# A change to a kernel

A Trainium2 kernel in raw Bass. Each change is traced through the code before it is run; then its result is given, and at the end why.

## The inputs

From the reference program:

~~~python
D_MODEL = 1024
BATCH = 1
SEQ = 512
DEPTH = 1
DEC_BATCH = 8
DEC_SEQ = 1
PAST_LEN = 4096
PAGE_SIZE = 128
MIX_WIDTH = D_MODEL
GM_WIDTH = MIX_WIDTH // 2
CV_WIDTH = MIX_WIDTH - GM_WIDTH
GM_HEADS = 4
GM_HEAD_DIM = GM_WIDTH // GM_HEADS
CHUNK = 128
CV_GROUPS = 4
CONV_WIDTH = 31
IN_COLS = 2 * GM_WIDTH + 2 * CV_WIDTH
N_MEM = 256
XA_HEADS = 4
XA_HEAD_DIM = D_MODEL // XA_HEADS
N_GROUPS = 4
EXPERTS_PER_GROUP = 8
TOP_K_IN_GROUP = 2
EXPERT_FF = D_MODEL // 4
EPS = 1e-6
kernel_name = "hymba_gmlp_conformer_memxattn_hmoe_step"
~~~

The reference program's inputs, by name, type and shape:

~~~text
x_prompt: float32 [1, 512, 1024]
x_sample: float32 [8, 1, 1024]
mem_prompt: float32 [1, 256, 1024]
cache_conv: float32 [1, 8, 30, 512]
cache_mem_k: float32 [1, 8, 256, 4, 256]
cache_mem_v: float32 [1, 8, 256, 4, 256]
norm_mix_g: float32 [1, 1024]
w_in: float32 [1, 1024, 2048]
gm_ln_g: float32 [1, 4, 128]
gm_ln_b: float32 [1, 4, 128]
gm_ws: float32 [1, 4, 128, 128]
gm_bs: float32 [1, 4, 128]
conv_w: float32 [1, 31, 512]
conv_b: float32 [1, 512]
cv_ln_g: float32 [1, 512]
cv_ln_b: float32 [1, 512]
w_out: float32 [1, 1024, 1024]
norm_mem_g: float32 [1, 1024]
norm_xa_g: float32 [1, 1024]
xa_wq: float32 [1, 1024, 1024]
xa_wk: float32 [1, 1024, 1024]
xa_wv: float32 [1, 1024, 1024]
xa_wo: float32 [1, 1024, 1024]
norm_ffn_g: float32 [1, 1024]
router_g: float32 [1, 1024, 4]
router_g_b: float32 [1, 4]
router_e: float32 [1, 1024, 4, 8]
router_e_b: float32 [1, 4, 8]
exp_w1: float32 [1, 4, 8, 1024, 256]
exp_w3: float32 [1, 4, 8, 1024, 256]
exp_w2: float32 [1, 4, 8, 256, 1024]
final_norm_g: float32 [1024]
~~~

## The kernel

This version passes the check below. Parts that the changes do not touch are left out, as marked.

~~~python
from contextlib import ExitStack
import numpy as np
import concourse.bass as bass
from concourse import mybir
F32 = mybir.dt.float32
F32R = mybir.dt.float32r
I32 = mybir.dt.int32
ALU = mybir.AluOpType
ACT = mybir.ActivationFunctionType
AX_X = mybir.AxisListType.X
P = 128
D = 1024
KT_D = D // P
SEQ = 512
NS = 8
T = SEQ + NS
HT = T // 2
R = NS * 4
TILES = [(0, P), (P, P), (2 * P, P), (3 * P, P), (SEQ, NS)]
NT = len(TILES)
GM = 512
HEADS = 4
TAPS = 31
# ... lines 24 to 30 left out
FF = 256
EPS = 1e-6
CHUNK = 2048
SLOT_BYTES = 4 * CHUNK
RAW = 4
BAND = 32
CAP = P // 2
# ... lines 38 to 49 stand in the diff
LIST = BAND
assert COLS <= LIST
RING = 7
ROWS = 4
ROUTE_BY_PE = {"first_pos": 1, "count": 2, "rank": 3, "block": 4, "starts": 5, "place": 6, "ids": 7, "of_slot": 8}
ROUTE_BY_DVE = {"first_hot": 2, "less": 3, "at_place": 4, "at_rank": 5, "over": 6}
TURNS = MORE_ITEMS // 4
EXPERT_BYTES = 3 * SLOT_BYTES
# ... lines 58 to 66 left out
SPREAD = 8
TURNED = [SPREAD - 1 if (q + n // 2) % 2 else 0 for q, r in enumerate(ALL_ROUNDS) for n in range(len(r))]
WHOLE = [p for p in range(EXPERTS) if CAPS[p] == P]
MASK = [TURNED[p] + (P // 2 if p in WHOLE[1::2] else 0) for p in range(EXPERTS)]
# ... lines 71 to 77 stand in the diff
    out, at = [], 0
    while at < len(values):
        n, step = 1, values[at + 1] - values[at] if at + 1 < len(values) else 0
# ... lines 81 to 89 left out
LOGIT_HALVES = [(0, 2 * P), (2 * P, T - 2 * P)]
LOGIT_BAND = P // 2
W_IN_COLS = [1024, 1536, 1280, 1792, 512, 768, 0, 256]
STREAM = ([("x", 0), ("x", 1)] + [("w_in", i) for i in range(8)] + [("mem", 0)]
# ... lines 94 to 101 left out
HOME = [HOMES.get(key, c % RAW) for c, key in enumerate(STREAM)]
BEFORE = [next((b for b in range(c - 1, -1, -1) if HOME[b] == HOME[c]), None) for c in range(len(STREAM))]
AT = {key: c for c, key in enumerate(STREAM)}
WEIGHTS = [key for key in STREAM if key[0][0] == "w"]
# ... lines 106 to 129 left out
    kind, i = WEIGHTS[n]
    if kind in ("wk", "wv"):
        return MM_AT[(kind, i // 2)] + 1
    return MM_AT[("wo", 2 * i + 1, 1) if kind == "wo" else (kind, 2 * i + 1)] + 1
def trunk_kernel(nc, a, outs):
    (y_prompt, y_sample, conv_prompt, conv_sample, gmv_prompt, gmv_sample, mem_k_out, mem_v_out) = outs
# ... lines 136 to 138 left out
    with ExitStack() as ctx:
        def sem(name):
            return ctx.enter_context(nc.semaphore(name))
        base = (nc.sbuf_base + 63) // 64 * 64
# ... lines 143 to 148 left out
        def at(name, shape, dt, offset):
            return nc.alloc_sbuf_tensor_at(name, shape, dt, offset=offset)
        def sb(name, shape, dt=F32):
            return at(name, shape, dt, room(4 * int(np.prod(shape[1:]))))
# ... lines 153 to 202 left out
        ids = sb("ids", [P, COLS], I32)
        gids = sb("gids", [P, COLS], I32)
        of_slot = sb("of_slot", [P, 2, COLS])
        now = sb("now", [P, 2, 2])
        g_idx = sb("g_idx", [P, 2], I32)
        s_idx = sb("s_idx", [P, 2], I32)
# ... lines 209 to 212 left out
        free_at = sb("free_at", [P, TURNS, 2], I32)
        tok_ss = sb("tok_ss", [P, NT])
        diag = at("diag", [P, NT, P], F32, z_at)
        band = sb("band", [P, BAND])
        two_rows = sb("two_rows", [P, NS, NS])
# ... lines 218 to 223 stand in the diff
        cHf = at("cHf", [P, 8, T], F32, ch_at)
        cLf = at("cLf", [P, 8, T], F32, cl_at)
        dw = [at(f"dw{i}", [P, 2, PE_TAPS, BAND], F32, o) for i, o in enumerate((extra_at, v_at))]
        conv_sq = at("conv_sq", [P, 4, T], F32, ch_at + 4 * ROW)
        xs_rows = at("xs_rows", [NS, D], F32, cl_at)
# ... lines 229 to 249 left out
        x2 = at("x2", [P, NT, D], F32, xh_at)
        fin_g = at("fin_g", [P, D], F32, xh_at + 4 * NT * D)
# ... lines 252 to 313 left out
        zone = [raw_at[0] + EXPERT_BYTES * i for i in range(5)]
# ... lines 315 to 319 left out
        w13 = [at(f"w13_{i}", [P, 2, KT_D, FF], F32, o) for i, o in enumerate(w13_at)]
        w2s = [at(f"w2_{i}", [P, 2, D], F32, o) for i, o in enumerate(w2_at)]
        row_hot = at("row_hot", [P, 2, NT, P], F32R, zone[3] + 2 * SLOT_BYTES)
        hot_col = at("hot_col", [P, 2, NT, LIST], F32, s_at)
        hot_no = at("hot_no", [P, 2, NT, LIST], F32R, s_at + 1280)
        hot_two = at("hot_two", [P, 2, NT, 2, LIST], F32, s_at + 2560)
        first_hot = at("first_hot", [P, NT, 2, CAP], F32R, s_at + 2560)
# ... lines 327 to 332 stand in the diff
        yr = [at(f"yr{i}", [P, 2, D], F32, zone[0] + SLOT_BYTES * i) for i in range(NT)]
        yo = [at(f"yo{i}", [P, D], F32, zone[4] + 4096 * i) for i in range(NT - 1)]
        sq_junk = at("sq_junk", [P, D], F32, zone[4] + 4096 * NT)
        PART = D // NS
        N_PARTS = NS * NS
        yr_s, yo_s, fin_gs, sq_junk_s = (at(name, [P, PART], F32, zone[4] + 4096 * (NT - 1) + 512 * i)
                                         for i, name in enumerate(("yr_s", "yo_s", "fin_gs", "sq_junk_s")))
        ps = [ctx.enter_context(nc.psum_tensor(f"ps{i}", [P, 2, 512], F32)) for i in range(4)]
        mm = ps[0:2]
        tv = [ps[2][:, b, :] for b in range(2)]
        ta = [ps[3][:, b, :] for b in range(2)]
# ... lines 344 to 399 left out
        route_made = sem("route_made")
# ... lines 401 to 422 left out
        rs_made = sem("rs_made")
        xe_zero = sem("xe_zero")
# ... lines 425 to 432 stand in the diff
        xv_ready = sem("xv_ready")
        hid_ready = sem("hid_ready")
        gate_ready = sem("gate_ready")
# ... lines 436 to 439 left out
        y_done = sem("y_done")
        y_half = sem("y_half")
        y_ready = sem("y_ready")
        y_stored = [sem(f"y_stored{i}") for i in range(ROWS)]
        pool_waits = sem("pool_waits")
        sp_waits = sem("sp_waits")
        yr_in = [sem(f"yr_in{i}") for i in range(NT)]
        rows_back = sem("rows_back")
        y_sum = sem("y_sum")
        y_total = sem("y_total")
        y_sq = sem("y_sq")
        y_ms = sem("y_ms")
        y_root = sem("y_root")
        y_out = sem("y_out")
        y_saved = sem("y_saved")
        fg_in = sem("fg_in")
# ... lines 456 to 461 left out
        def block_read(eng, n):
            kind, i = WEIGHTS[n]
            if kind in ("wk", "wv") and i % 2 == 0:
                eng.wait_ge(kv_half, (2 if kind == "wv" else 0) + i // 2 + 1)
            else:
                eng.wait_ge(mm_ready, mm_after(n))
        def raw_in(eng, key):
            c = AT[key]
            loads = sum(int(STREAM[i][0] != "x" and STREAM[i] != ("w_in", 0)) for i in range(c + 1) if HOME[i] == HOME[c])
            eng.wait_ge(landed[HOME[c]], 16 * loads)
            return raw[HOME[c]]
        def x_row(eng, j):
# ... lines 474 to 476 left out
            eng.wait_ge(x_landed[j], 16)
            return raw[HOME[AT[("x", j // 2)]]][:, (j % 2) * D:(j % 2 + 1) * D]
# ... lines 479 to 486 stand in the diff
        block = ctx.enter_context(nc.Block())
        @block.sync
        def _(sp):
            def load(c):
                kind, i = STREAM[c]
# ... lines 492 to 565 left out
            def wait(s, value):
                sp.wait_ge(s, value)
                sp.sem_inc(sp_waits, 1)
            def load_half(s, e, h):
                dst = w13[s][:].rearrange("p w k f -> p w (k f)")
                src = (w1, w3)[h]
                sp.dma_start(dst[:, h:h + 1, :], src[bass.ds(e, 1)].rearrange("o p f -> p o f")).then_inc(w13_in[h][s], 16)
# ... lines 573 to 575 left out
            def load_down(s, e):
                sp.dma_start(w2s[s][:].rearrange("p k d -> p (k d)").rearrange("p (o f) -> p o f", o=1),
                             w2[bass.ds(e, 1)].rearrange("o p f -> p o f")).then_inc(w2_in[s], 16)
# ... lines 579 to 599 left out
            load_down(4, 4)
            sp.wait_ge(xe_landed[0], 16)
            load_gate_up(5, 5)
# ... lines 603 to 610 stand in the diff
                        sp.wait_ge(free, q + 1)
                        for p, e in zip(coming, which):
                            load_half(p % RING, e, h)
                        if q == 0 and h == 0:
                            sp.wait_ge(route_by_pe, ROUTE_BY_PE["of_slot"])
                            load_down(5, 5)
                    sp.wait_ge(y_done, q + 1)
                    for p, e in zip(coming, which):
                        load_down(p % RING, e)
            sp.wait_ge(route_made, 4)
            sp.wait_ge(pass_ready, 1)
            loops_n = sp.value_load(more[0:1, 0:1], min_val=1, max_val=TURNS)
            with sp.Fori(0, loops_n) as it:
                for r in range(2):
                    which = [expert_at(it * 4 + (FIXED + 2 * r + n)) for n in range(2)]
                    rounds = sp.value_load(free_at[0:1, bass.ds(it, 1), r:r + 1].rearrange("p t o -> p (t o)"),
                                           min_val=1, max_val=PAIRS + 2 * TURNS)
# ... lines 628 to 654 stand in the diff
            sp.wait_ge(y_saved, 16 * (NT + 1))
            sp.wait_ge(out_stored, 16)
# ... lines 657 to 661 left out
        def _(act):
            act.dma_start(cols[:], a["columns"]).then_inc(params_in, 16)
# ... lines 664 to 675 left out
            def square(k, n0):
                if n0 + k >= 2:
                    act.wait_ge(sq_added, n0 + k - 1)
                act.activation(zt[k % 2][:], xT[:, k, :], ACT.Square).then_inc(sq_ready, 1)
# ... lines 680 to 859 left out
            act.dma_start(gk[:], a["norm_ffn_g"][0].rearrange("(p k) -> p k", k=KT_D)).then_inc(r_in, 16)
            act.dma_start(r_bias[:, 0:NG], a["router_g_b"][0:1, :].broadcast_to([P, NG])).then_inc(r_in, 16)
# ... lines 862 to 874 left out
            act.activation(rs5[:], rs5[:], ACT.Sqrt).then_inc(rs_root, 1)
            for j, (t0, n) in enumerate(TILES):
# ... lines 877 to 879 left out
                for b in range(2):
                    src = take(f"t{j}{b}")
                    act.activation(x2[0:n, j, 512 * b:512 * b + 512], src[0:n, :], ACT.Copy).then_inc(ta_used, 1)
                act.wait_ge(ta_used, TA_AT[f"t{j}1"] + 1)
# ... lines 884 to 893 stand in the diff
            def silu_of(q, j, rs, old=True):
                act.wait_ge(gate_ready, q + 1)
                if old:
# ... lines 897 to 930 stand in the diff
        def _(dve):
            own_n = [0]
            def link(ins):
                own_n[0] += 1
                ins.then_inc(own, 1)
                dve.wait_ge(own, own_n[0])
# ... lines 937 to 1407 left out
            for i in range(2):
                slot_b = slot_f[:, 0, i, :].rearrange("p (t o) -> p t o", o=1).broadcast_to([P, NT, P])
                dve.tensor_tensor(row_hot[:, i], row_n.broadcast_to([P, NT, P]), slot_b, ALU.is_equal).then_inc(hot_ready, 1)
# ... lines 1411 to 1422 left out
            dve.tensor_copy(order[0:1, 0:EXPERTS], mm[0][0:1, 1, EXPERTS:2 * EXPERTS]).then_inc(order_ready, 1)
            dve.wait_ge(route_by_pe, ROUTE_BY_PE["ids"])
            listed = mm[1][:, 0, P:P + COLS]
            link(dve.tensor_scalar(empty[:], listed, 0.0, float(NOBODY), ALU.is_equal, ALU.mult))
# ... lines 1427 to 1438 stand in the diff
            items = count_to[0:1, 0:OVER].rearrange("p (m o) -> p m o", o=1).broadcast_to([1, OVER, EXPERTS])
            ends_b = through[0:1].rearrange("p (o e) -> p o e", o=1).broadcast_to([1, OVER, EXPERTS])
# ... lines 1441 to 1443 left out
            total = through[0:1, EXPERTS - 1:EXPERTS]
# ... lines 1445 to 1448 left out
            def gate_of(q, j, rs, old=True):
                dve.wait_ge(silu_ready, q + 1)
                dve.wait_ge(hid_ready, q + 1)
                if old:
                    dve.wait_ge(at_done, q)
                dve.scalar_tensor_tensor(gated[:], ta[1][:, 0:FF], rs, silu[:], ALU.mult, ALU.mult).then_inc(gated_ready, 1)
            def act_columns_out(q, old=True):
                dve.wait_ge(at_done, q + 1)
                if old:
                    dve.wait_ge(y_done, q)
                dve.tensor_copy(aT[:], ta[0][:, 0:2 * P].rearrange("p (k t) -> p k t", k=2)).then_inc(at_ready, 1)
            def rows_out(q, i, weight):
                for b in range(2):
# ... lines 1462 to 1508 stand in the diff
            def open_tv(name):
                assert TV_ORDER[tv_n[0]] == name, (name, TV_ORDER[tv_n[0]])
# ... lines 1511 to 1592 left out
            for m in range(2, 16):
# ... lines 1594 to 1600 left out
                if m >= 12:
                    if m == 12:
                        pe.wait_ge(z_act, 8)
                    for j in ((0, 1), (2, 3), (4,), ())[m - 12]:
                        t0, n = TILES[j]
# ... lines 1606 to 1609 left out
            def mem_turned(i):
                slot = raw_in(pe, ("mem", 0))
                out = open_tv(f"mem{i}")
                for kk in range(2):
                    for t in range(2):
                        c = t * D + (2 * i + kk) * P
# ... lines 1616 to 1622 stand in the diff
                    for c in range(4):
                        last = pe.matmul(out[r // 2][c * BAND:(c + 1) * BAND, r % 2, :], dw[c // 2][rows, c % 2, k - V_TAPS, :],
                                         glu[rows, c, k:k + SEQ], start=k == V_TAPS, stop=k == TAPS - 1)
# ... lines 1626 to 1629 left out
                pe.wait_ge(glu_ready, 4)
                pe.wait_ge(dw_ready, 4)
# ... lines 1632 to 1638 stand in the diff
                for r in range(4):
                    rows = slice(r * BAND, (r + 1) * BAND)
                    for c in range(4):
# ... lines 1642 to 1648 stand in the diff
                pe.wait_ge(convs_done, 4)
                o = open_tv("cs")
# ... lines 1651 to 1884 left out
            pe.matmul(mm[1][:, 1, EXPERTS:2 * EXPERTS], over_b, through_of[:], start=True, stop=True).then_inc(route_by_pe, 1)
# ... lines 1886 to 1899 left out
            def slot_lists():
                pe.wait_ge(rs_hot_ready, 2)
                listed(ta[0], lambda n, i, j: hot_two[0:n, i, j].rearrange("p w c -> p (w c)"), lambda x: x.bitcast(F32))
            def gathered_columns(i, gathers):
                pe.wait_ge(xe_landed[i], 16 * gathers)
                rows = xe[i][:].rearrange("s (p k) -> s k p", k=KT_D)
# ... lines 1906 to 1914 stand in the diff
                for h, ready in enumerate((gate_ready, hid_ready)):
                    for s, count in loads:
                        pe.wait_ge(w13_in[h][s], count * 16)
# ... lines 1918 to 1924 stand in the diff
                        between()
            def act_columns(q, old=True):
                pe.wait_ge(gated_ready, q + 1)
                if old:
                    pe.wait_ge(at_ready, q)
                rows = gated[:].rearrange("s (p k) -> s k p", k=2)
                for k in range(2):
                    last = turn(ta[0][:, k * P:(k + 1) * P], rows[:, k, :])
                last.then_inc(at_done, 1)
            def down(q, loads, old=True):
                pe.wait_ge(at_ready, q + 1)
                if old:
                    pe.wait_ge(y_ready, q * 2)
                for s, count in loads:
                    pe.wait_ge(w2_in[s], count * 16)
                cap = P // len(loads)
                for b in range(2):
                    c = slice(512 * b, 512 * b + 512)
                    for k in range(2):
                        for n, (s, _) in enumerate(loads):
                            half = slice(n * cap, (n + 1) * cap)
                            last = pe.matmul(mm[1][half, b, :], aT[:, k, half], w2s[s][:, k, c], start=k == 0, stop=k == 1)
                    last.then_inc((y_half, y_done)[b], 1)
            def slots_of(q):
                return [(p % RING, p // RING + 1) for p in ROUNDS[q]]
            kept_busy(ta[1][:, 0:P], 6)
# ... lines 1951 to 1979 stand in the diff
        def _(pool):
            def wait(s, value):
                pool.wait_ge(s, value)
                pool.sem_inc(pool_waits, 1)
            pool.memset(ident[:], 0.0).then_inc(pool_made, 1)
            pool.wait_ge(pool_made, 1)
            pool.affine_select(out=ident[:], in_=ident[:], compare_op=ALU.not_equal, fill=1.0, base=0,
                               pattern=[[-1, P]], channel_multiplier=1).then_inc(pool_made, 1)
            pool.memset(upper[:], 1.0).then_inc(pool_made, 1)
            pool.wait_ge(pool_made, 3)
            pool.affine_select(out=upper[:], in_=upper[:], compare_op=ALU.is_gt, fill=0.0, base=0,
                               pattern=[[1, P]], channel_multiplier=-1).then_inc(pool_made, 1)
            pool.memset(two_rows[:], 0.0).then_inc(pool_made, 1)
            pool.memset(same_token[:], 1.0).then_inc(pool_made, 1)
            pool.wait_ge(pool_made, 6)
            for i in range(2):
                pool.wait_ge(pool_made, 6 + 2 * i)
                pool.affine_select(out=two_rows[:], in_=two_rows[:], compare_op=ALU.not_equal, fill=1.0, base=-NS * i,
                                   pattern=[[-2 * NS, NS], [-1, NS]], channel_multiplier=1).then_inc(pool_made, 1)
                pool.affine_select(out=same_token[:], in_=same_token[:], compare_op=ALU.is_ge, fill=0.0, base=(NS - 1) * i,
                                   pattern=[[NS * (2 * i - 1), NS], [0, NS]], channel_multiplier=1 - 2 * i).then_inc(pool_made, 1)
            pool.wait_ge(consts_in, 16 * 6)
            pool.affine_select(out=wsT[:], in_=wsT[:], compare_op=ALU.is_ge, fill=0.0, base=0,
                               pattern=[[0, HEADS], [1, P]], channel_multiplier=-1).then_inc(masked, 1)
# ... lines 2004 to 2013 left out
            for h in range(HEADS):
# ... lines 2015 to 2019 left out
                pool.dma_start(qb[h % 2][:], q_rows[h:h + 1].broadcast_to([P, NS, XH_DIM])).then_inc(qb_in[h % 2], 16)
# ... lines 2021 to 2025 left out
            pool.iota(prio[:], pattern=[[-1, 8]], base=8, channel_multiplier=0,
                      allow_small_or_imprecise_dtypes=True).then_inc(route_made, 1)
            for row, values in ((rank_row, [BY_RANK.index(p) for p in range(EXPERTS)]),
                                (first_row, [FIRST[p] + CAPS[p] - OVER_FIRST + (MASK[p] << MASK_AT) for p in BY_RANK]),
                                (cap_row, [CAPS[p] for p in BY_RANK]), (place_cap, CAPS)):
# ... lines 2031 to 2037 stand in the diff
                pool.memset(key_row[:, e:e + 1], -float((e + 1) * STATIC_KEY))
            pool.iota(key_row[:, STATIC:], pattern=[[-1, EXPERTS - STATIC]], base=EXPERTS - STATIC - 1, channel_multiplier=0,
                      allow_small_or_imprecise_dtypes=True)
            pool.iota(token_no[:], pattern=[[P, NT]], base=-NO_TOKEN, channel_multiplier=1,
                      allow_small_or_imprecise_dtypes=True)
            pool.iota(part_no[:], pattern=[[0, 1]], base=0, channel_multiplier=1,
                      allow_small_or_imprecise_dtypes=True).then_inc(route_made, 1)
            pool.iota(ident_no[:], pattern=[[1, 2], [2 * P, NT]], base=1, channel_multiplier=2,
                      allow_small_or_imprecise_dtypes=True).then_inc(route_made, 1)
            for b in range(P // BAND):
                pool.iota(row_to[:, b * BAND:(b + 1) * BAND].rearrange("p (g r) -> p g r", g=SPREAD),
                          pattern=[[1, SPREAD], [SPREAD, BAND // SPREAD]], base=b * BAND, channel_multiplier=0,
                          allow_small_or_imprecise_dtypes=True)
            pool.iota(count_to[:], pattern=[[1, LIST]], base=0, channel_multiplier=0,
                      allow_small_or_imprecise_dtypes=True).then_inc(route_made, 1)
            add_squares(1, 7)
            pool.wait_ge(tv_ready, TV_AT["r2"] + 1)
            pool.memset(xe[0][:], 0.0).then_inc(xe_zero, 1)
            pool.memset(xe[1][:], 0.0).then_inc(xe_zero, 1)
            def gather(i, index):
                pool.indirect_dma_start(out=xe[i][:], out_offset=None, in_=x_rows,
                                        in_offset=bass.IndirectOffsetOnAxis(ap=index, axis=0),
                                        bounds_check=T - 1, oob_is_err=False).then_inc(xe_landed[i], 16)
            def scatter(i, index):
                pool.indirect_dma_start(out=y_rows, out_offset=bass.IndirectOffsetOnAxis(ap=index, axis=0),
                                        in_=xe[i][:], in_offset=None, bounds_check=2 * T - 1,
                                        oob_is_err=False).then_inc(y_stored[i], 16)
# ... lines 2065 to 2068 left out
            gather(0, first_gids[:])
            pool.wait_ge(gids_ready, 2)
            gather(1, gids[:, 1:2])
            pool.wait_ge(pass_ready, 1)
# ... lines 2073 to 2105 stand in the diff
        ("conv_sample", (1, NS, PAST, GM)), ("gmv_prompt", (1, 1, P, GM)), ("gmv_sample", (1, NS, 1, GM)),
        ("mem_k_prompt", (1, 1, MEM, HEADS, XH_DIM)), ("mem_v_prompt", (1, 1, MEM, HEADS, XH_DIM))]
def laid_out(inputs):
# ... lines 2109 to 2111 left out
        if kind in ("wk", "wv"):
# ... lines 2113 to 2139 left out
        "final_g_parts": np.tile(inputs["final_norm_g"].reshape(NS, D // NS), (NS, 1)),
# ... lines 2141 to 2156 left out
~~~

## The check

Each version is built for the chip and then run in the instruction-level simulator with its race detector on. The run must end, and the outputs must be finite and agree with the reference within bounds. A version can fail by a data race, a semaphore race, a deadlock, NaN or inf, wrong values, a read of memory that it has not written, or a refusal by the build. The simulator fills memory that was never written with NaN and refuses most reads of bytes that still belong to an earlier tile.

## Change 1, to the kernel above

~~~diff
--- before.py
+++ after.py
@@ -38,12 +38,15 @@
 SINGLES = 4
 STATIC = 7
 ROUNDS = []
-for kind in "PPPPSPPPSQSPQS":
+for kind in "PPPPSPPPSQSQSP":
     p = ROUNDS[-1][-1] + 1 if ROUNDS else 0
     ROUNDS.append(tuple(range(p, p + {"S": 1, "P": 2, "Q": 4}[kind])))
 PAIRS = len(ROUNDS)
 FIXED = 28
-assert ROUNDS[-1][-1] + 1 == FIXED and PAIRS % 2 == 0
+assert ROUNDS[-1][-1] + 1 == FIXED
+LATE = PAIRS - 1
+LATE_PLACES = ROUNDS[LATE]
+LOOP_J = (LATE % 2, (LATE + 1) % 2)
 OVER = 2 * T // CAP
 MORE_ITEMS = EXPERTS - FIXED + OVER
 COLS = PAIRS + MORE_ITEMS // 2 + 2
@@ -71,7 +74,11 @@
 MASK_AT = 13
 assert max(MASK) < P and P * 2 ** 6 == 1 << MASK_AT
 ROUND_OF = {p: q for q, r in enumerate(ROUNDS) for p in r}
-FREE_AT = [max(ROUND_OF[FIXED + 2 * r + n - RING] for n in range(2)) + 1 for r in range(2)]
+BEFORE_LOOP = LATE_PLACES[0]
+LOOP_SLOTS = [(BEFORE_LOOP + n) % RING for n in range(4)]
+LATE_SLOTS = [(BEFORE_LOOP + 4 + n) % RING for n in range(2)]
+assert len(LATE_PLACES) == 2
+FREE_AT = [max(ROUND_OF[BEFORE_LOOP + 2 * r + n - RING] for n in range(2)) + 1 for r in range(3)]
 OVER_BLOCK = 2 * len(ALL_ROUNDS)
 STEP_LIMIT = 1 << 15
 def runs_of(values):
@@ -218,6 +225,7 @@
         same_token = sb("same_token", [NS * NS, NS, NS])
         cs = sb("cs", [P, 4, NS])
         fin_ss = sb("fin_ss", [P, NT])
+        late_no = sb("late_no", [P, 1])
         first_gids = sb("first_gids", [P, 1], I32)
         first_no = sb("first_no", [P, NT, 2], F32R)
         token_no = sb("token_no", [P, NT])
@@ -327,6 +335,11 @@
         run_sum = at("run_sum", [P, NT - 1, EXPERTS], F32, ch_at + 6912)
         xe = [at(f"xe{i}", [P, D], F32, o) for i, o in enumerate((rstd_at, z_at, glu_at, glu_at + 4096))]
         xeT = [at(f"xeT{i}", [P, KT_D, P], F32, ch_at + 4096 * i) for i in range(2)]
+        xeT.append(at("xeT2", [P, KT_D, P], F32, zone[4]))
+        token_row = at("token_row", [P, T], F32, zone[4] + 2 * 4096)
+        hot_late = at("hot_late", [P, SEQ], F32, zone[4] + 3 * 4096)
+        hot_s = at("hot_s", [P, NS, NS * NS + 1], F32, zone[4] + 4 * 4096 + 2048)
+        hot_s_rows = hot_s[:].rearrange("p c w -> p (c w)")
         silu = at("silu", [P, FF], F32, s_at)
         gated = at("gated", [P, FF], F32, s_at + 1024)
         aT = at("aT", [P, 2, P], F32, s_at + 2048)
@@ -425,8 +438,8 @@
         out_stored = sem("out_stored")
         w13_in = [[sem(f"w13_in{i}_{h}") for i in range(RING)] for h in range(2)]
         w2_in = [sem(f"w2_in{i}") for i in range(RING)]
-        gi_made = sem("gi_made")
-        si_made = sem("si_made")
+        idx_made = sem("idx_made")
+        y_pair = sem("y_pair")
         xe_landed = [sem(f"xe_landed{i}") for i in range(ROWS)]
         xt_done = sem("xt_done")
         xa_ready = sem("xa_ready")
@@ -479,8 +492,13 @@
         w1 = a["exp_w1"][0].rearrange("g e (p k) f -> (g e) p (k f)", k=KT_D)
         w3 = a["exp_w3"][0].rearrange("g e (p k) f -> (g e) p (k f)", k=KT_D)
         w2 = a["exp_w2"][0].rearrange("g e (p k) f -> (g e) p (k f)", k=2)
-        LOOP_ROWS = (PAIRS % ROWS, (PAIRS + 1) % ROWS)
+        LOOP_ROWS = (LATE % ROWS, (LATE + 1) % ROWS)
+        LATE_ROWS = (LATE + 2) % ROWS
+        def late_sums(t):
+            return (mm[0], ps[2], mm[1], mm[0])[t]
         def scattered(i, q):
+            return len(range(i, q, ROWS)) + int(i == LATE_ROWS)
+        def gathered(i, q):
             return len(range(i, q, ROWS))
         def values_done(eng, i):
             eng.wait_ge(tv_ready, TV_AT["or0" if i in (0, 1, 4, 5) else "or1"] + 1)
@@ -603,8 +621,8 @@
             def expert_at(p):
                 return sp.value_load(order[0:1, bass.ds(p, 1)], min_val=0, max_val=EXPERTS - 1)
             sp.wait_ge(order_ready, 1)
-            for q, places in enumerate(ROUNDS):
-                coming = [p + RING for p in places if p + RING < FIXED]
+            for q, places in enumerate(ROUNDS[:LATE]):
+                coming = [p + RING for p in places if p + RING < BEFORE_LOOP]
                 if coming:
                     which = [expert_at(p) for p in coming]
                     for h, free in enumerate((gate_ready, hid_ready)):
@@ -628,27 +646,35 @@
                     for h, free in enumerate((gate_ready, hid_ready)):
                         wait(free, rounds)
                         for n in range(2):
-                            load_half(2 * r + n, which[n], h)
+                            load_half(LOOP_SLOTS[2 * r + n], which[n], h)
                     wait(y_done, rounds)
                     for n in range(2):
-                        load_down(2 * r + n, which[n])
-            sp.wait_ge(y_done, PAIRS)
-            sp.dma_start(fin_g[:], a["final_norm_g"].rearrange("(o d) -> o d", o=1).broadcast_to([P, D])).then_inc(fg_in, 16)
-            sp.dma_start(fin_gs[0:N_PARTS], a["final_g_parts"]).then_inc(fg_in, 16)
+                        load_down(LOOP_SLOTS[2 * r + n], which[n])
+            which = [expert_at(p) for p in LATE_PLACES]
+            for h, free in enumerate((gate_ready, hid_ready)):
+                sp.wait_ge(free, FREE_AT[2])
+                for i, e in zip(LATE_SLOTS, which):
+                    load_half(i, e, h)
+            sp.wait_ge(y_done, FREE_AT[2])
+            for i, e in zip(LATE_SLOTS, which):
+                load_down(i, e)
             for i in range(ROWS):
                 if i in LOOP_ROWS:
-                    wait(y_stored[i], loops_n * 16 + 16 * scattered(i, PAIRS))
+                    wait(y_stored[i], loops_n * 16 + 16 * scattered(i, LATE))
                 else:
-                    sp.wait_ge(y_stored[i], 16 * scattered(i, PAIRS))
+                    sp.wait_ge(y_stored[i], 16 * scattered(i, LATE))
             sp.sem_inc(rows_back, 1)
             rows = y_rows.rearrange("(t k) d -> t k d", k=2)
             for t, (t0, n) in enumerate(TILES[:4]):
                 sp.dma_start(yr[t][:], rows[t0:t0 + n]).then_inc(yr_in[t], 16)
-            sp.wait_ge(y_out, 1)
+                if t == 1:
+                    sp.dma_start(fin_g[:], a["final_norm_g"].rearrange("(o d) -> o d", o=1).broadcast_to([P, D])).then_inc(fg_in, 16)
+                    sp.dma_start(fin_gs[0:N_PARTS], a["final_g_parts"]).then_inc(fg_in, 16)
+            for t, (t0, n) in enumerate(TILES[:3]):
+                sp.wait_ge(y_out, t + 1)
+                sp.dma_start(y_prompt[0, t0:t0 + n, :], yo[t][:]).then_inc(y_saved, 16)
+            sp.wait_ge(y_out, 4)
             sp.dma_start(y_sample[:, 0, :].rearrange("t (c f) -> (t c) f", f=PART), yo_s[0:N_PARTS]).then_inc(y_saved, 16)
-            for t, (t0, n) in enumerate(TILES[:3]):
-                sp.wait_ge(y_out, t + 2)
-                sp.dma_start(y_prompt[0, t0:t0 + n, :], yo[t][:]).then_inc(y_saved, 16)
             t0, n = TILES[3]
             sp.wait_ge(y_out, 5)
             sp.dma_start(y_prompt[0, t0:t0 + n, 0:512], yo[3][:, 0:512]).then_inc(y_saved, 16)
@@ -884,10 +910,10 @@
                 act.dma_start(x_rows[t0:t0 + n, :], x2[0:n, j, :]).then_inc(x_stored, 16)
             act.wait_ge(g_dif, 2)
             act.activation(w_ex[:, 0, :], w_ex[:, 0, :], ACT.Exp).then_inc(g_exp, 1)
-            def columns_left(q, j, old=True):
+            def columns_left(q, j, read=None):
                 act.wait_ge(xt_done, q + 1)
-                if old:
-                    act.wait_ge(hid_ready, q - 1)
+                if read is not None:
+                    act.wait_ge(hid_ready, read)
                 for k in range(4):
                     last = act.activation(xeT[j][:, k, :], tv[0][:, k * P:(k + 1) * P], ACT.Copy, scale=gk[:, k:k + 1])
                 last.then_inc(xa_ready, 1)
@@ -897,34 +923,44 @@
                     act.wait_ge(gated_ready, q)
                 act.activation(silu[:], mm[0][:, j, 0:FF], ACT.Silu, scale=rs).then_inc(silu_ready, 1)
             act.wait_ge(r_in, 48)
-            columns_left(0, 0, False)
+            columns_left(0, 0)
             act.wait_ge(gids_ready, 3)
-            for q in range(PAIRS):
+            for q in range(LATE):
                 silu_of(q, q % 2, of_slot[:, 0, q:q + 1], q >= 1)
-                if q + 1 < PAIRS:
-                    columns_left(q + 1, (q + 1) % 2, q + 1 >= 2)
+                if q + 1 < LATE:
+                    columns_left(q + 1, (q + 1) % 2, q if q >= 1 else None)
+            columns_left(LATE, 2, LATE)
             act.wait_ge(pass_ready, 1)
             loops_n = act.value_load(more[0:1, 0:1], min_val=1, max_val=MORE_ITEMS // 4)
             with act.Fori(0, loops_n) as it:
-                columns_left(it * 2 + PAIRS, 0)
+                columns_left(it * 2 + (LATE + 1), LOOP_J[0], it * 2 + (LATE - 1))
                 act.wait_ge(rs_made, it + 1)
-                silu_of(it * 2 + PAIRS, 0, now[:, 0, 0:1])
-                columns_left(it * 2 + (PAIRS + 1), 1)
-                silu_of(it * 2 + (PAIRS + 1), 1, now[:, 0, 1:2])
+                silu_of(it * 2 + LATE, LOOP_J[0], now[:, 0, 0:1])
+                columns_left(it * 2 + (LATE + 2), LOOP_J[1], it * 2 + LATE)
+                silu_of(it * 2 + (LATE + 1), LOOP_J[1], now[:, 0, 1:2])
+            silu_of(loops_n * 2 + LATE, LOOP_J[0], of_slot[:, 0, LATE:LATE + 1])
             act.activation(pmax[:, 0, 0:1], ones[:, 0:1], ACT.Sqrt)
             act.wait_ge(rows_back, 1)
             act.dma_start(yr_s[:], y_rows[2 * SEQ:2 * T].rearrange("r (c f) -> (r c) f", f=PART)).then_inc(yr_in[4], 16)
-            act.wait_ge(y_total, 1)
+            def squares(t):
+                act.wait_ge(y_sum, t + 1)
+                if t == 3:
+                    act.wait_ge(y_sq, 3)
+                elif t:
+                    act.wait_ge(y_sq, t)
+                act.activation(sq_junk[:], x2[:, t, :], ACT.Square, accum_out=fin_ss[:, t:t + 1]).then_inc(y_sq, 1)
+            def root_of(ss, n):
+                act.wait_ge(y_ms, n)
+                act.activation(ss, ss, ACT.Sqrt).then_inc(y_root, 1)
+            for t in range(3):
+                squares(t)
+                root_of(fin_ss[:, t:t + 1], t + 1)
+            act.wait_ge(y_total, 5)
             act.activation(sq_junk_s[0:N_PARTS], ta[1][0:N_PARTS, 0:PART], ACT.Square,
                            accum_out=fin_ss[0:N_PARTS, 4:5]).then_inc(y_sq, 1)
-            act.wait_ge(y_ms, 1)
-            act.activation(fin_ss[0:N_PARTS, 4:5], fin_ss[0:N_PARTS, 4:5], ACT.Sqrt).then_inc(y_root, 1)
-            for t in range(4):
-                act.wait_ge(y_sum, t + 1)
-                act.wait_ge(y_sq, t + 1)
-                act.activation(sq_junk[:], x2[:, t, :], ACT.Square, accum_out=fin_ss[:, t:t + 1]).then_inc(y_sq, 1)
-                act.wait_ge(y_ms, t + 2)
-                act.activation(fin_ss[:, t:t + 1], fin_ss[:, t:t + 1], ACT.Sqrt).then_inc(y_root, 1)
+            squares(3)
+            root_of(fin_ss[0:N_PARTS, 4:5], 4)
+            root_of(fin_ss[:, 3:4], 5)
             act.wait_ge(y_out, 6)
             act.dma_start(y_prompt[0, TILES[3][0]:SEQ, 512:D], yo[3][:, 512:D]).then_inc(y_saved, 16)
         @block.vector
@@ -1427,12 +1463,12 @@
             link(dve.scalar_tensor_tensor(ids[:], listed, -1.0, empty[:], ALU.add, ALU.add))
             dve.tensor_scalar(gids[:], ids[:], 1, None, ALU.arith_shift_right).then_inc(gids_ready, 1)
             gk_b = gk[:, 4:8].rearrange("p (k o) -> p k o", o=1).broadcast_to([P, 4, P])
-            def columns_right(q, j, old=True):
+            def columns_right(q, j, read=None):
                 dve.wait_ge(xt_done, q + 1)
-                if old:
-                    dve.wait_ge(hid_ready, q - 1)
+                if read is not None:
+                    dve.wait_ge(hid_ready, read)
                 dve.tensor_tensor(xeT[j][:, 4:8, :], tv[1].rearrange("p (k t) -> p k t", k=4), gk_b, ALU.mult).then_inc(xv_ready, 1)
-            columns_right(0, 0, False)
+            columns_right(0, 0)
             dve.wait_ge(route_by_pe, ROUTE_BY_PE["of_slot"])
             dve.tensor_copy(of_slot[:], ta[0][:, 0:2 * LIST].rearrange("p (w c) -> p w c", w=2)[:, :, 0:COLS]).then_inc(gids_ready, 1)
             link(dve.tensor_copy(through[:], mm[1][:, 1, EXPERTS:2 * EXPERTS]))
@@ -1462,47 +1498,65 @@
                     dve.wait_ge((y_half, y_done)[b], q + 1)
                     half = xe[i][:, 512 * b:512 * b + 512]
                     dve.scalar_tensor_tensor(half, mm[1][:, b, :], weight, half, ALU.mult, ALU.add).then_inc(y_ready, 1)
-            for q in range(PAIRS):
+            for q in range(LATE):
                 gate_of(q, q % 2, of_slot[:, 0, q:q + 1], q >= 1)
-                if q + 1 < PAIRS:
-                    columns_right(q + 1, (q + 1) % 2, q + 1 >= 2)
+                if q + 1 < LATE:
+                    columns_right(q + 1, (q + 1) % 2, q if q >= 1 else None)
                 act_columns_out(q, q >= 1)
                 rows_out(q, q % ROWS, of_slot[:, 1, q:q + 1])
+            columns_right(LATE, 2, LATE)
             loops_n = dve.value_load(more[0:1, 0:1], min_val=1, max_val=MORE_ITEMS // 4)
             with dve.Fori(0, loops_n) as it:
-                columns_right(it * 2 + PAIRS, 0)
+                columns_right(it * 2 + (LATE + 1), LOOP_J[0], it * 2 + (LATE - 1))
                 dve.wait_ge(rs_made, it + 1)
-                gate_of(it * 2 + PAIRS, 0, now[:, 0, 0:1])
-                columns_right(it * 2 + (PAIRS + 1), 1)
-                act_columns_out(it * 2 + PAIRS)
-                rows_out(it * 2 + PAIRS, LOOP_ROWS[0], now[:, 1, 0:1])
-                gate_of(it * 2 + (PAIRS + 1), 1, now[:, 0, 1:2])
-                act_columns_out(it * 2 + (PAIRS + 1))
-                rows_out(it * 2 + (PAIRS + 1), LOOP_ROWS[1], now[:, 1, 1:2])
-            def add_experts(t):
-                dve.wait_ge(yr_in[t], 16)
-                dve.tensor_tensor(x2[:, t, :], yr[t][:, 0, :], yr[t][:, 1, :], ALU.add).then_inc(y_sum, 1)
-            def root_of_mean(mean, n, total):
-                dve.tensor_scalar(mean, total, 1.0 / D, 4.0 * EPS, ALU.mult, ALU.add).then_inc(y_ms, 1)
+                gate_of(it * 2 + LATE, LOOP_J[0], now[:, 0, 0:1])
+                columns_right(it * 2 + (LATE + 2), LOOP_J[1], it * 2 + LATE)
+                act_columns_out(it * 2 + LATE)
+                rows_out(it * 2 + LATE, LOOP_ROWS[0], now[:, 1, 0:1])
+                gate_of(it * 2 + (LATE + 1), LOOP_J[1], now[:, 0, 1:2])
+                act_columns_out(it * 2 + (LATE + 1))
+                rows_out(it * 2 + (LATE + 1), LOOP_ROWS[1], now[:, 1, 1:2])
+            dve.wait_ge(route_made, 6)
+            link(dve.tensor_copy(late_no[:], gids[:, LATE:LATE + 1]))
+            dve.tensor_scalar(hot_late[:], token_row[:, 0:SEQ], late_no[:, 0:1], None, ALU.is_equal)
+            of_sample = token_row[:, SEQ:T].rearrange("p (o t) -> p o t", o=1).broadcast_to([P, NS, NS])
+            own_parts = hot_s[:, :, 0:NS * NS].rearrange("p c (t e) -> p c t e", e=NS)[:, :, :, 0]
+            dve.tensor_scalar(own_parts, of_sample, late_no[:, 0:1], None, ALU.is_equal)
+            late = loops_n * 2 + LATE
+            gate_of(late, LOOP_J[0], of_slot[:, 0, LATE:LATE + 1])
+            act_columns_out(late)
+            rows_out(late, LATE_ROWS, of_slot[:, 1, LATE:LATE + 1])
+            def add_late(t):
+                dve.wait_ge(y_pair, t + 1)
+                dve.wait_ge(y_total, t + 1)
+                row = x2[:, t, :].rearrange("p (b f) -> p b f", b=2)
+                dve.tensor_tensor(row, late_sums(t)[:], row, ALU.add).then_inc(y_sum, 1)
+            def mean_of(ss, total):
+                dve.tensor_scalar(ss, total, 1.0 / D, 4.0 * EPS, ALU.mult, ALU.add).then_inc(y_ms, 1)
+            def factor_of(ss, n):
                 dve.wait_ge(y_root, n)
-                link(dve.reciprocal(mean, mean))
-            def normed(t):
-                dve.wait_ge(y_sq, t + 2)
-                root_of_mean(fin_ss[:, t:t + 1], t + 2, fin_ss[:, t:t + 1])
-                for b in range(2 if t == 3 else 1):
-                    c = slice(512 * b, 512 * b + 512) if t == 3 else slice(0, D)
-                    dve.scalar_tensor_tensor(yo[t][:, c], x2[:, t, c], fin_ss[:, t:t + 1], fin_g[:, c],
-                                             ALU.mult, ALU.mult).then_inc(y_out, 1)
-            add_experts(0)
+                link(dve.reciprocal(ss, ss))
+            def normed(t, c):
+                dve.scalar_tensor_tensor(yo[t][:, c], x2[:, t, c], fin_ss[:, t:t + 1], fin_g[:, c],
+                                         ALU.mult, ALU.mult).then_inc(y_out, 1)
+            add_late(0)
             dve.wait_ge(fg_in, 32)
-            dve.wait_ge(y_total, 2)
-            root_of_mean(fin_ss[0:N_PARTS, 4:5], 1, ta[0][0:N_PARTS, 0:1])
+            for t in range(3):
+                add_late(t + 1)
+                dve.wait_ge(y_sq, t + 1)
+                mean_of(fin_ss[:, t:t + 1], fin_ss[:, t:t + 1])
+                factor_of(fin_ss[:, t:t + 1], t + 1)
+                normed(t, slice(0, D))
+            dve.wait_ge(y_total, 6)
+            mean_of(fin_ss[0:N_PARTS, 4:5], ta[0][0:N_PARTS, 0:1])
+            dve.wait_ge(y_sq, 5)
+            mean_of(fin_ss[:, 3:4], fin_ss[:, 3:4])
+            factor_of(fin_ss[0:N_PARTS, 4:5], 4)
             dve.scalar_tensor_tensor(yo_s[0:N_PARTS], ta[1][0:N_PARTS, 0:PART], fin_ss[0:N_PARTS, 4:5], fin_gs[0:N_PARTS],
                                      ALU.mult, ALU.mult).then_inc(y_out, 1)
-            for t in range(4):
-                if t + 1 < 4:
-                    add_experts(t + 1)
-                normed(t)
+            factor_of(fin_ss[:, 3:4], 5)
+            for b in range(2):
+                normed(3, slice(512 * b, 512 * b + 512))
         @block.tensor
         def _(pe):
             tv_n, ta_n = [0], [0]
@@ -1616,7 +1670,7 @@
                         last = turn(out[:, (2 * kk + t) * P:(2 * kk + t + 1) * P], slot[:, c:c + P])
                 last.then_inc(tv_ready, 1)
             MEM_AT = {V_TAPS + 6: 2, V_TAPS + 8: 3}
-            LATE = 3
+            LAST_TAPS = 3
             def conv_taps():
                 def one_tap(k, r):
                     rows = slice(r * BAND, (r + 1) * BAND)
@@ -1632,7 +1686,7 @@
                 for k in range(V_TAPS, TAPS):
                     if k in MEM_AT:
                         mem_turned(MEM_AT[k])
-                    if k < TAPS - LATE:
+                    if k < TAPS - LAST_TAPS:
                         for r in range(4):
                             one_tap(k, r)
                 pe.wait_ge(part_done, 4 * V_TAPS)
@@ -1642,7 +1696,7 @@
                         pe.matmul(out[r // 2][c * BAND:(c + 1) * BAND, r % 2, :], ident[rows, rows], conv[rows, c, 0:SEQ],
                                   start=False, stop=False)
                 for g in range(2):
-                    for k in range(TAPS - LATE, TAPS):
+                    for k in range(TAPS - LAST_TAPS, TAPS):
                         for r in (2 * g, 2 * g + 1):
                             last = one_tap(k, r)
                     last.then_inc(mm_ready, 1)
@@ -1906,9 +1960,10 @@
                 for k in range(KT_D):
                     last = turn(tv[k // 4][:, (k % 4) * P:(k % 4 + 1) * P], rows[:, k, :])
                 last.then_inc(xt_done, 1)
-            def hidden(q, j, loads, old=True, between=None):
-                pe.wait_ge(xa_ready, q + 1)
-                pe.wait_ge(xv_ready, q + 1)
+            def hidden(q, j, loads, old=True, between=None, turned=None):
+                n_turned, columns = turned or (q + 1, xeT[j])
+                pe.wait_ge(xa_ready, n_turned)
+                pe.wait_ge(xv_ready, n_turned)
                 if old:
                     pe.wait_ge(gated_ready, q - 1)
                 cap = P // len(loads)
@@ -1918,7 +1973,7 @@
                     for k in range(KT_D):
                         for n, (s, _) in enumerate(loads):
                             half = slice(n * cap, (n + 1) * cap)
-                            last = pe.matmul((mm[0][half, j, 0:FF], ta[1][half, 0:FF])[h], xeT[j][:, k, half], w13[s][:, h, k, :],
+                            last = pe.matmul((mm[0][half, j, 0:FF], ta[1][half, 0:FF])[h], columns[:, k, half], w13[s][:, h, k, :],
                                              start=k == 0, stop=k == KT_D - 1)
                     last.then_inc(ready, 1)
                     if between and h == 0:
@@ -1951,29 +2006,54 @@
             pe.wait_ge(tv_used, len(TV_ORDER))
             gathered_columns(0, 1)
             kept_busy(ta[1][:, 0:P], 4)
-            for q in range(PAIRS):
+            for q in range(LATE):
                 hidden(q, q % 2, slots_of(q), q >= 2, slot_lists if q == 0 else None)
-                if q + 1 < PAIRS:
+                if q + 1 < LATE:
                     gathered_columns((q + 1) % ROWS, (q + 1) // ROWS + 1)
                 act_columns(q, q >= 1)
                 down(q, slots_of(q), q >= 1)
+            gathered_columns(LATE_ROWS, gathered(LATE_ROWS, LATE) + 1)
             pe.wait_ge(pass_ready, 1)
             loops_n = pe.value_load(more[0:1, 0:1], min_val=1, max_val=MORE_ITEMS // 4)
+            pe.wait_ge(xa_ready, LATE + 1)
+            pe.wait_ge(xv_ready, LATE + 1)
             with pe.Fori(0, loops_n) as it:
-                slots = [(0, it + 5), (1, it + 5)]
-                gathered_columns(LOOP_ROWS[0], it + (PAIRS // ROWS + 1))
-                hidden(it * 2 + PAIRS, 0, slots)
-                gathered_columns(LOOP_ROWS[1], it + ((PAIRS + 1) // ROWS + 1))
-                act_columns(it * 2 + PAIRS)
-                down(it * 2 + PAIRS, slots)
-                slots = [(2, it + 5), (3, it + 5)]
-                hidden(it * 2 + (PAIRS + 1), 1, slots)
-                act_columns(it * 2 + (PAIRS + 1))
-                down(it * 2 + (PAIRS + 1), slots)
+                slots = [(i, it + ((BEFORE_LOOP + n) // RING + 1)) for n, i in enumerate(LOOP_SLOTS)]
+                gathered_columns(LOOP_ROWS[0], it + (LATE // ROWS + 1))
+                hidden(it * 2 + LATE, LOOP_J[0], slots[0:2], turned=(it * 2 + (LATE + 2), xeT[LOOP_J[0]]))
+                gathered_columns(LOOP_ROWS[1], it + ((LATE + 1) // ROWS + 1))
+                act_columns(it * 2 + LATE)
+                down(it * 2 + LATE, slots[0:2])
+                hidden(it * 2 + (LATE + 1), LOOP_J[1], slots[2:4], turned=(it * 2 + (LATE + 3), xeT[LOOP_J[1]]))
+                act_columns(it * 2 + (LATE + 1))
+                down(it * 2 + (LATE + 1), slots[2:4])
+            late = loops_n * 2 + LATE
+            slots = [(i, (BEFORE_LOOP + 4 + n) // RING + 1) for n, i in enumerate(LATE_SLOTS)]
+            hidden(late, LOOP_J[0], slots, turned=(LATE + 1, xeT[2]))
+            act_columns(late)
+            down(late, slots)
+            def late_rows(t, b):
+                return pe.matmul(late_sums(t)[:, b, :], hot_late[:, t * P:(t + 1) * P], xe[LATE_ROWS][:, 512 * b:512 * b + 512],
+                                 start=True, stop=True)
+            pe.wait_ge(y_ready, loops_n * 4 + (2 * LATE + 1))
+            late_rows(0, 0)
+            late_rows(1, 0)
+            pe.wait_ge(y_ready, loops_n * 4 + (2 * LATE + 2))
+            late_rows(0, 1).then_inc(y_total, 1)
+            late_rows(1, 1).then_inc(y_total, 1)
+            for t in (2, 3):
+                if t == 3:
+                    pe.wait_ge(y_sum, 1)
+                for b in range(2):
+                    last = late_rows(t, b)
+                last.then_inc(y_total, 1)
             pe.wait_ge(yr_in[4], 16)
-            pe.matmul(ta[1][0:N_PARTS, 0:PART], two_rows[:].rearrange("p t c -> p (t c)"), yr_s[:], start=True,
-                      stop=True).then_inc(y_total, 1)
-            pe.wait_ge(y_sq, 1)
+            pe.matmul(ta[1][0:N_PARTS, 0:PART], two_rows[:].rearrange("p t c -> p (t c)"), yr_s[:], start=True, stop=False)
+            for c in range(NS):
+                last = pe.matmul(ta[1][0:N_PARTS, 0:PART], hot_s_rows[:, c * NS * NS:(c + 1) * NS * NS], xe[LATE_ROWS][:, c * PART:(c + 1) * PART], start=False,
+                                 stop=c == NS - 1)
+            last.then_inc(y_total, 1)
+            pe.wait_ge(y_sq, 4)
             pe.matmul(ta[0][0:N_PARTS, 0:1], same_token[:].rearrange("p t c -> p (t c)"), fin_ss[0:N_PARTS, 4:5], start=True,
                       stop=True).then_inc(y_total, 1)
         @block.gpsimd
@@ -2031,7 +2111,7 @@
                 for n0, n, value, step in runs_of(values):
                     pool.iota(row[:, n0:n0 + n], pattern=[[step, n]], base=value, channel_multiplier=0,
                               allow_small_or_imprecise_dtypes=True)
-            pool.iota(free_at[:, 1:, :], pattern=[[2, TURNS - 1], [1, 2]], base=PAIRS + 1, channel_multiplier=0)
+            pool.iota(free_at[:, 1:, :], pattern=[[2, TURNS - 1], [1, 2]], base=LATE + 1, channel_multiplier=0)
             for r in range(2):
                 pool.iota(free_at[:, 0, r:r + 1], pattern=[[0, 1]], base=FREE_AT[r], channel_multiplier=0)
             for e in range(STATIC):
@@ -2073,33 +2153,42 @@
             for i in range(2, ROWS):
                 pool.memset(xe[i][:], 0.0).then_inc(xe_zero, 1)
             pool.wait_ge(xe_zero, ROWS)
-            for q in range(PAIRS):
+            scatter(LATE_ROWS, ids[:, LATE:LATE + 1])
+            for q in range(LATE):
                 pool.wait_ge(xt_done, q + 1)
-                i = (q + 2) % ROWS
-                if q + 2 >= ROWS:
+                i, column = (q + 2) % ROWS, q + 2 + int(q + 2 >= LATE)
+                if scattered(i, q + 2):
                     pool.wait_ge(y_stored[i], 16 * scattered(i, q + 2))
-                gather(i, gids[:, q + 2:q + 3])
+                gather(i, gids[:, column:column + 1])
+                if q == LATE - 1:
+                    pool.wait_ge(y_stored[LATE_ROWS], 16 * scattered(LATE_ROWS, LATE))
+                    gather(LATE_ROWS, gids[:, LATE:LATE + 1])
                 pool.wait_ge(y_ready, 2 * (q + 1))
                 scatter(q % ROWS, ids[:, q:q + 1])
+            pool.memset(hot_s_rows[:, 0:NS * NS * NS], 0.0).then_inc(route_made, 1)
+            pool.iota(token_row[:], pattern=[[1, T]], base=0, channel_multiplier=0,
+                      allow_small_or_imprecise_dtypes=True).then_inc(route_made, 1)
             loops_n = pool.value_load(more[0:1, 0:1], min_val=1, max_val=MORE_ITEMS // 4)
             with pool.Fori(0, loops_n) as it:
-                wait(y_ready, it * 4 + 2 * PAIRS)
+                wait(y_ready, it * 4 + 2 * LATE)
                 pool.tensor_copy(now[:], of_slot[:, :, bass.ds(it * 2 + PAIRS, 2)]).then_inc(rs_made, 1)
                 for i in LOOP_ROWS:
-                    wait(xe_landed[i], it * 16 + 16 * (scattered(i, PAIRS) + 1))
-                    wait(y_stored[i], it * 16 + 16 * scattered(i, PAIRS))
-                pool.tensor_copy(g_idx[:], gids[:, bass.ds(it * 2 + (PAIRS + 2), 2)]).then_inc(gi_made, 1)
-                pool.tensor_copy(s_idx[:], ids[:, bass.ds(it * 2 + PAIRS, 2)]).then_inc(si_made, 1)
-                wait(gi_made, it + 1)
-                wait(si_made, it + 1)
+                    wait(xe_landed[i], it * 16 + 16 * (gathered(i, LATE) + 1))
+                    wait(y_stored[i], it * 16 + 16 * scattered(i, LATE))
+                pool.tensor_copy(g_idx[:], gids[:, bass.ds(it * 2 + (PAIRS + 2), 2)]).then_inc(idx_made, 1)
+                pool.tensor_copy(s_idx[:], ids[:, bass.ds(it * 2 + PAIRS, 2)]).then_inc(idx_made, 1)
+                wait(idx_made, it * 2 + 2)
                 for j, i in enumerate(LOOP_ROWS):
-                    wait(y_ready, it * 4 + (2 * PAIRS + 2 * (j + 1)))
+                    wait(y_ready, it * 4 + (2 * LATE + 2 * (j + 1)))
                     scatter(i, s_idx[:, j:j + 1])
                 for j, i in enumerate(LOOP_ROWS):
-                    wait(y_stored[i], it * 16 + 16 * (scattered(i, PAIRS) + 1))
+                    wait(y_stored[i], it * 16 + 16 * (scattered(i, LATE) + 1))
                     gather(i, g_idx[:, j:j + 1])
             for i in LOOP_ROWS:
-                wait(xe_landed[i], loops_n * 16 + 16 * (scattered(i, PAIRS) + 1))
+                wait(xe_landed[i], loops_n * 16 + 16 * (gathered(i, LATE) + 1))
+            for t in range(4):
+                pool.wait_ge(yr_in[t], 16)
+                pool.tensor_tensor(x2[:, t, :], yr[t][:, 0, :], yr[t][:, 1, :], ALU.add).then_inc(y_pair, 1)
 _IN = ["x_prompt", "x_sample", "mem_prompt", "cache_conv", "gm_ln_g", "gm_ln_b", "gm_ws", "gm_bs", "norm_ffn_g", "router_g",
        "router_g_b", "router_e", "router_e_b", "exp_w1", "exp_w3", "exp_w2", "final_norm_g"]
 _OUT = [("y_prompt", (1, SEQ, D)), ("y_sample", (NS, 1, D)), ("conv_prompt", (1, 1, PAST, GM)),
~~~

### Trace

1. Hunks in order.
- `ROUNDS` tail becomes Q S P; new `LATE`, `LOOP_J`.
- `LOOP_SLOTS`, `LATE_SLOTS`, `FREE_AT` with three entries.
- New SBUF `late_no`; `xeT2`, `token_row`, `hot_late`, `hot_s` placed in `zone[4]`.
- `idx_made` replaces `gi_made` and `si_made`; new `y_pair`.
- `LOOP_ROWS`, `LATE_ROWS`, `late_sums` (mm[0], ps[2], mm[1], mm[0]), `scattered`, `gathered`.
- SP: rounds up to `LATE`, loop slots, late loads, `fin_g` load moved, store order.
- ACT and DVE: columns to `xeT[2]`, late round after the loop, new final norm order.
- PE: `LAST_TAPS` rename, `turned`, late round, one-hot matmuls.
- Pool: `free_at` base, early scatter, late gather, memset, iota, final adds.

2. Numbers. "PPPPSPPPSQSQSP" gives places q0 0-1, q1 2-3, q2 4-5, q3 6-7, q4 8, q5 9-10, q6 11-12, q7 13-14, q8 15, q9 16-19, q10 20, q11 21-24, q12 25, q13 26-27. So `PAIRS`=14, `LATE`=13, `BEFORE_LOOP`=26, `LOOP_J`=(1,0), `LOOP_ROWS`=(1,2), `LATE_ROWS`=3. `LOOP_SLOTS`=[5,6,0,1], `LATE_SLOTS`=[2,3]. `FREE_AT` comes from places (19,20), (21,22), (23,24) and is [11,12,12].

3. Load counts per ring slot. Places 0 to 25 load slots 0 to 4 four times and slots 5, 6 three times. The PE waits `it + ((26+n)//7 + 1)`: 4, 4, 5, 5 on trip 0, which is the next load for slots 5, 6, 0, 1. Late slots wait (30//7+1)=5 and (31//7+1)=5, the fifth load of slots 2 and 3. `free_at` base 14 for trip 1 means round 13, the first loop round, is done. The counts agree.

4. What lies under `zone[4]`? `zone[i] = raw_at[0] + EXPERT_BYTES * i` for five zones of 24576 bytes, and `row_hot` sits in the third part of `zone[3]`, the size of a `w2` tile. The zones therefore look like expert slots, `zone[4]` like slot 4. The lines that set `w13_at` and `w2_at` are left out, so the mapping is read only from this layout. Slot 4 holds places 4, 11, 18, 25. It is in neither `LOOP_SLOTS` nor `LATE_SLOTS`, and its last reader is round 12.

5. New tiles in `zone[4]`, in bytes: `xeT2` 0-4096, `token_row` 8192-10272, `hot_late` 12288-14336, `hot_s` 18432-20512 (8×65×4 = 2080). With a slot of gate 0-8192, up 8192-16384 and down 16384-24576, each write needs round 12 done.
- `columns_left(LATE, 2, LATE)` waits `hid_ready >= 13`, after round 12's gate and up matmuls.
- The Pool memset and iota follow `pool.wait_ge(y_ready, 26)`, which follows `y_done` 13.
- `hot_late` is written after the loop.
Slot 4 is free before each write.

6. `hot_s` writes. The memset covers flat elements 0-511. `own_parts` writes flat c·65 + 8t, at most 455+56 = 511. The PE reads flat c·64 + m, so ones fall at m = c + 8t, the `(t c)` row of `yo_s`. Elements 512-519 are never touched. The shape works out.

7. `route_made`. The printed increments are `prio`, `part_no`, `ident_no` and `count_to`, which make 4 and match `sp.wait_ge(route_made, 4)`. The memset and iota make 5 and 6, and `dve.wait_ge(route_made, 6)` needs both. All increments come from Pool and the later two fire long after the waits on 4 or less have passed.

8. PE read of `hot_late` and `hot_s`. The two `tensor_scalar` writes carry no increment. The PE waits `y_ready >= loops_n*4 + 27`, raised by `rows_out(late)`, several DVE instructions later on a queue that the Trainium skill page "PSUM — Partial Sum Buffer" calls strict FIFO. In between stand DVE waits and `gate_of`, so the writes precede that increment in the stream. `late_no` is linked before its use.

9. Turned columns. `xt_done` reaches 13 after rounds 0-12 and 14 after the late gather. Does `gathered_columns(LATE_ROWS, 4)` overwrite `tv` while round 12's copies read it? `hidden(12)` waited `xa_ready` and `xv_ready >= 13` before it. The next turn in the loop is guarded by the new waits on 14. In the loop `turned` counts 15 and 16 match `columns_left(14)` and `columns_left(15)`. `xeT[1]` was last read in round 11 (`hid_ready >= 12`) and `xeT[0]` in round 12 (13). These close.

10. Pool gathers. `scattered(3, x)` counts the early zero scatter. At q=1, i=3 it waits 16 for that scatter before gathering into `xe[3]`. At q=11, i=1, column 14, wait 48 (rounds 1, 5, 9). At q=12, i=2, column 15, wait 48 (rounds 2, 6, 10). The late gather waits `y_stored[3] >= 64` (early, 3, 7, 11) and is the fourth gather into `xe[3]`, matching the PE's 4. Loop waits: `gathered(1,13)+1` = 4 and PE `13//4+1` = 4, `14//4+1` = 4. The early scatter reads `ids`, which `gids_ready >= 2` covers, since `gids` follows the linked `ids`. It writes zero rows that no other round scatters, so `y_rows` is complete.

11. Final loads against the late round. SP now loads `yr[t]` at `zone[0] + 8192·t`, t = 0 to 3, bytes 0-32768, which is zone 0 and the first third of zone 1: slots 0 and 1. Their last readers are in the last loop round, and the `y_stored` waits on rows 1 and 2 follow its `y_ready`. Late weights are in slots 2 and 3, at byte 49152 or above. No overlap arises.

12. `yo` and small tiles. `yo[0]` covers `xeT2`, `yo[2]` covers `token_row`, `yo[3]` covers `hot_late`. `normed(3)` follows `y_total >= 6`, after all `late_rows`. `yr_s`, `yo_s`, `fin_gs`, `sq_junk_s` lie at 16384-18432, below `hot_s`. `sq_junk` starts at 4096·5 = 20480, and the memset part of `hot_s` ends at 18432+2048 = 20480. The accessed bytes meet without overlapping.

13. `fin_g` and `x2` at `xh_at`. The removed `sp.wait_ge(y_done, PAIRS)` guarded the `fin_g` load, which suggests that ring slots 5 and 6 alias this area; the deciding lines are left out. Those slots are last read in the first round of the last trip. The load now follows the `y_stored[2]` wait, which is later. Pool's `x2` writes follow `yr_in[t]`, later still.

14. PSUM at the end. `late_rows(0,0)` writes bank 0 of mm[0], last read by the `silu` of the last loop round; the late `silu` read bank 1 and precedes `gated_ready`. ps[2] was last read by column copies the PE waited on. mm[1] for t=2 follows `y_ready` 28 + 4·loops_n. mm[0] for t=3 waits `y_sum >= 1`. `late_rows(·,0)` reads the first half of `xe[3]` while DVE writes the second, which are disjoint. `ta[1]` is read by ACT after `y_total >= 5` and by DVE after `y_root >= 4`, which follows that read. `ta[0]` is written after `y_sq >= 4`.

15. Final semaphores. `y_sq`: tiles 0-2 give 1-3, the sample 4, tile 3 gives 5. `y_ms` and `y_root` follow the same order; `y_out` gives 1-3, sample 4, halves 5 and 6, matching SP and ACT. `add_late(1)` needs `y_total >= 2` with no dependence on ACT. `add_late(3)` needs `y_total` 4, which needs only `y_sum` 1. `squares(3)` waits `y_sq >= 3` for `sq_junk`. No cycle appears. `idx_made` waits for both increments of a trip.

16. Weighing. No count or overlap fails. The riskiest new accesses are the `zone[4]` tiles over weight slot 4, closed by `hid_ready >= 13` and `y_ready >= 26`, and the unsignalled `hot_late` write, closed by the `y_ready` wait. Some risk stays in left-out layout lines. The forecast is a pass.

Verdict before the run: it passes the check (chance of passing: 66 in 100).

### Result

The version passed the check. It also gave the right result on a Trainium2 chip.

## Why change 1 passed

A near version read memory that it had not written, or went out of bounds:

~~~text
RuntimeError: Attempt to read data for sbuf tensor hot_s_226 (id: 183) accessed memory that's potentially conflicting with
  - hot_s_own_227 (line 157, 
~~~

From that version to this one:

~~~diff
--- before.py
+++ after.py
@@ -339,6 +339,6 @@
         token_row = at("token_row", [P, T], F32, zone[4] + 2 * 4096)
         hot_late = at("hot_late", [P, SEQ], F32, zone[4] + 3 * 4096)
-        hot_s = at("hot_s", [P, NS, NS * NS], F32, zone[4] + 4 * 4096 + 2048)
-        hot_s_own = at("hot_s_own", [P, NS, NS * NS + 1], F32, zone[4] + 4 * 4096 + 2048)
+        hot_s = at("hot_s", [P, NS, NS * NS + 1], F32, zone[4] + 4 * 4096 + 2048)
+        hot_s_rows = hot_s[:].rearrange("p c w -> p (c w)")
         silu = at("silu", [P, FF], F32, s_at)
         gated = at("gated", [P, FF], F32, s_at + 1024)
@@ -1521,5 +1521,5 @@
             dve.tensor_scalar(hot_late[:], token_row[:, 0:SEQ], late_no[:, 0:1], None, ALU.is_equal)
             of_sample = token_row[:, SEQ:T].rearrange("p (o t) -> p o t", o=1).broadcast_to([P, NS, NS])
-            own_parts = hot_s_own[:, :, 0:NS * NS].rearrange("p c (t e) -> p c t e", e=NS)[:, :, :, 0]
+            own_parts = hot_s[:, :, 0:NS * NS].rearrange("p c (t e) -> p c t e", e=NS)[:, :, :, 0]
             dve.tensor_scalar(own_parts, of_sample, late_no[:, 0:1], None, ALU.is_equal)
             late = loops_n * 2 + LATE
@@ -2051,5 +2051,5 @@
             pe.matmul(ta[1][0:N_PARTS, 0:PART], two_rows[:].rearrange("p t c -> p (t c)"), yr_s[:], start=True, stop=False)
             for c in range(NS):
-                last = pe.matmul(ta[1][0:N_PARTS, 0:PART], hot_s[:, c, :], xe[LATE_ROWS][:, c * PART:(c + 1) * PART], start=False,
+                last = pe.matmul(ta[1][0:N_PARTS, 0:PART], hot_s_rows[:, c * NS * NS:(c + 1) * NS * NS], xe[LATE_ROWS][:, c * PART:(c + 1) * PART], start=False,
                                  stop=c == NS - 1)
             last.then_inc(y_total, 1)
@@ -2166,5 +2166,5 @@
                 pool.wait_ge(y_ready, 2 * (q + 1))
                 scatter(q % ROWS, ids[:, q:q + 1])
-            pool.memset(hot_s[:], 0.0).then_inc(route_made, 1)
+            pool.memset(hot_s_rows[:, 0:NS * NS * NS], 0.0).then_inc(route_made, 1)
             pool.iota(token_row[:], pattern=[[1, T]], base=0, channel_multiplier=0,
                       allow_small_or_imprecise_dtypes=True).then_inc(route_made, 1)
~~~

The late round needs a one-hot operand for the sample rows: Pool zeroes it, DVE writes it with a pitch of 65 elements, and the PE reads it with a pitch of 64, so that the write at c·65 + 8t lands at column c + 8t of block c. Both pitches run over the same 2048 bytes of each partition.

The near version declared them as two tensors, `hot_s` and `hot_s_own`, both at `zone[4] + 4 * 4096 + 2048`. DVE wrote `own_parts` under `hot_s_own`, and a read under `hot_s` was refused; the only read of that tensor in the printed lines is the PE matmul of `hot_s[:, c, :]`. The message names the two tensors but not the instruction. The deciding rule comes from the check and the message: most reads of bytes that belong to another tile are refused, this one among them.

This version keeps one tensor, and `hot_s_rows = hot_s[:].rearrange("p c w -> p (c w)")` gives the memset and the matmul a flat view of it. The memset covers flat elements 0 to 511, the highest DVE write is 7·65 + 56 = 511, and the PE reads 0 to 511, all under one name. The near version addresses the same bytes, so the refusal concerns the two declarations and not the range; no chip run of the near version is shown.

The trace in hindsight. Step 6 decided it: it placed memset, DVE write and PE read within flat elements 0 to 511, but did not state that all three use one tensor name, which is what the near version lacked.



Steps 4, 5, 11 and 13 rested on left-out lines (`w13_at`, `w2_at`, what lies at `xh_at`), with the slot layout inferred from `zone`. Step 7 counted only the printed increments of `route_made`, and step 10 relied on `gids_ready >= 2` although not all lines that may raise it are printed. The pass settles that these raise no race or refused read in the check, including the `hot_late` and `hot_s` writes of step 8, which carry no increment of their own.

To carry over. When a raw Bass change writes and reads one SBUF area with two different pitches, check that the memset, the write and the read are all views of one declared tensor, and that the range read lies inside the range written under that name.
